# A change to a kernel

A Trainium2 kernel in Tile. Each change is traced through the code before it is run; then its result is given, and at the end why.

## The inputs

From the reference program:

~~~python
D_MODEL = 1024
BATCH = 1
SEQ = 256
DEPTH = 2
N_MEM = 256
N_Q_HEADS = 8
N_KV_HEADS = 2
HEAD_DIM = 64
Q_GROUP = N_Q_HEADS // N_KV_HEADS
WINDOW = 128
BLOCK = 128
ROT_DIM = HEAD_DIM // 4
ROPE_THETA = 500000.0
SSM_WIDTH = D_MODEL // 2
SSM_GROUP = 16
SSM_GROUPS = SSM_WIDTH // SSM_GROUP
SSM_STATE = 64
POOL_WINDOWS = (2, 4, 8, 16)
POOL_WIDTH = D_MODEL // 2
POOL_GROUP = POOL_WIDTH // len(POOL_WINDOWS)
X_HEADS = 4
X_HEAD_DIM = D_MODEL // X_HEADS
D_FF = 2816
N_EXPERTS = 8
TOP_K = 2
D_FF_EXPERT = 3584
N_BRANCHES = 3
Q_WIDTH = N_Q_HEADS * HEAD_DIM
KV_WIDTH = N_KV_HEADS * HEAD_DIM
ATTN_WIDTH = Q_WIDTH
SPLITS = (Q_WIDTH, Q_WIDTH + KV_WIDTH, Q_WIDTH + 2 * KV_WIDTH, Q_WIDTH + 2 * KV_WIDTH + SSM_WIDTH, Q_WIDTH + 2 * KV_WIDTH + SSM_WIDTH + POOL_WIDTH)
IN_WIDTH = SPLITS[-1] + N_BRANCHES * D_MODEL
DN_ALPHA = (2.0 * DEPTH) ** 0.25
DN_BETA = (8.0 * DEPTH) ** -0.25
N_DENSE = (DEPTH + 1) // 2
N_MOE = DEPTH // 2
LN_EPS = 1e-5
NEG_INF = -1e30
~~~

The reference program's inputs, by name, type and shape:

~~~text
x: float32 [1, 256, 1024]
mem: float32 [1, 256, 1024]
w_in: float32 [2, 1024, 4864]
b_gate: float32 [2, 3072]
attn_sinks: float32 [2, 8]
ssm_a_re: float32 [2, 32, 64]
ssm_a_im: float32 [2, 32, 64]
ssm_log_dt: float32 [2, 32]
ssm_b_re: float32 [2, 32, 64, 16]
ssm_b_im: float32 [2, 32, 64, 16]
ssm_c_re: float32 [2, 32, 16, 64]
ssm_c_im: float32 [2, 32, 16, 64]
ssm_d: float32 [2, 512]
ssm_w_glu: float32 [2, 512, 1024]
pool_w: float32 [2, 4, 128, 128]
pool_scale: float32 [2, 512]
w_br_attn: float32 [2, 512, 1024]
w_br_ssm: float32 [2, 512, 1024]
w_br_pool: float32 [2, 512, 1024]
w_o: float32 [2, 1024, 1024]
ln1_g: float32 [2, 1024]
ln1_b: float32 [2, 1024]
xa_wq: float32 [2, 1024, 1024]
xa_wkv: float32 [2, 1024, 2048]
xa_wo: float32 [2, 1024, 1024]
ln2_g: float32 [2, 1024]
ln2_b: float32 [2, 1024]
ffn_w_gu: float32 [1, 1024, 5632]
ffn_w_down: float32 [1, 2816, 1024]
moe_w_router: float32 [1, 1024, 8]
moe_b_router: float32 [1, 8]
moe_w_gu: float32 [1, 8, 1024, 7168]
moe_w_down: float32 [1, 8, 3584, 1024]
ln3_g: float32 [2, 1024]
ln3_b: float32 [2, 1024]
~~~

## The kernel

This version passes the check below. Parts that the changes do not touch are left out, as marked.

~~~python
import math
from contextlib import ExitStack
import numpy as np
import concourse.bass as bass
import concourse.tile as tile
from concourse import mybir
from concourse.bass import ds
from concourse._compat import with_exitstack
F32 = mybir.dt.float32
F32R = mybir.dt.float32r
I32 = mybir.dt.int32
AF = mybir.ActivationFunctionType
# ... lines 13 to 15 left out
P = 128
S = 256
D = 1024
KD = D // P
L = 2
CH = 2048
HC = 1024
# ... lines 23 to 25 left out
NT = 16
POOLW = (2, 4, 8, 16)
DFF = 2816
NFB = DFF // P
E = 8
# ... lines 31 to 52 left out
NCC = _o
# ... lines 54 to 75 left out
def _ws(w):
    k, n = w.shape
    a = w.reshape(k // P, P, n // P, P).transpose(1, 2, 0, 3).reshape(P, -1, CH)
    return a.transpose(1, 0, 2)
def _xs(w):
    k, n = w.shape
    a = w.reshape(k // P, P, n).transpose(1, 0, 2).reshape(P, -1, CH)
    return a.transpose(1, 0, 2)
def _pack_weights(d):
    out = []
    qperm = np.concatenate([np.concatenate([np.arange(HD) + HD * j, np.arange(HD) + HD * (4 + j)]) for j in range(4)])
    for l in range(L):
        w = d["w_in"][l]
        out.append(_ws(w[:, 768:1280]))
        out.append(_xs(w[:, 0:512][:, qperm]))
        out.append(_xs(w[:, 512:768]))
        out.append(_ws(w[:, 1280:1792]))
        wg = w[:, 1792:].reshape(D, 3, D)
        out.append(_ws(wg[:, 2]))
        out.append(_ws(d["w_br_pool"][l]))
        out.append(_ws(wg[:, 0]))
        out.append(_ws(wg[:, 1]))
        out.append(_ws(d["w_br_attn"][l][qperm]))
        wg = d["ssm_w_glu"][l].reshape(512, 2, 4, P).transpose(0, 2, 1, 3).reshape(512, 1024)
        out.append(_ws(wg))
# ... lines 101 to 108 stand in the diff
            out.append(_ws(wg))
            out.append(_xs(d["ffn_w_down"][0]))
    for e in range(E):
        wg = d["moe_w_gu"][0, e].reshape(KD, P, 2, NEB, 512).transpose(3, 2, 1, 0, 4)
        wg = wg.reshape(2 * NEB, P, KD, 512).reshape(2 * NEB, P, 2, CH).transpose(0, 2, 1, 3)
        out.append(wg.reshape(4 * NEB, P, CH))
        out.append(_xs(d["moe_w_down"][0, e]))
    return np.ascontiguousarray(np.concatenate(out, axis=0))
def _pack_params(d):
    r = np.zeros((L, P, NPC), np.float32)
    for l in range(L):
        def put(name, a):
            r[l, :, PC[name][0]:PC[name][1]] = a.reshape(P, -1)
        def st(a):
            return a.reshape(NT, P).T
        put("bg", d["b_gate"][l].reshape(24, P).T)
        put("psc", d["pool_scale"][l].reshape(4, P).T)
        put("dsk", d["ssm_d"][l].reshape(4, P).T)
        put("ar", st(d["ssm_a_re"][l]))
        put("ai", st(d["ssm_a_im"][l]))
        put("ldt", st(np.repeat(d["ssm_log_dt"][l][:, None], 64, axis=1)))
        put("snk", np.tile(d["attn_sinks"][l][None, :], (P, 1)))
        for nm, key, tr in (("bre", "ssm_b_re", False), ("bim", "ssm_b_im", False),
# ... lines 132 to 135 left out
            blk = np.zeros((NT, 2, 64, 2, 16), np.float32)
            a = a.reshape(NT, 2, 64, 16)
            blk[:, 0, :, 0] = a[:, 0]
            blk[:, 1, :, 1] = a[:, 1]
            put(nm, blk.reshape(NT, P, 32).transpose(1, 0, 2))
        put("pw", d["pool_w"][l].transpose(1, 0, 2))
    return r
# ... lines 143 to 162 stand in the diff
        if stop != "tap:" + name or lcur[0] != 0 or not cond:
            return
        n = int(np.prod(ap.shape[1:]))
        if ap.dtype != F32:
            ap = ap.bitcast(F32)
        dims = " ".join("abcd"[:len(ap.shape) - 1])
        if len(ap.shape) > 2:
            ap = ap.rearrange("p " + dims + " -> p (" + dims + ")")
# ... lines 171 to 177 stand in the diff
    cst = cp.tile([P, NCC], F32, name="cst")
    nc.sync.dma_start(cst, cst_in)
    def C(name):
        return cst[:, CC[name][0]:CC[name][1]]
    ident = C("id")
    def hi_of(dst, src, scale=1.0):
        A.activation(dst, src, AF.Copy, scale=scale)
    def lo_of(dst, src, hi):
        V.tensor_sub(dst, src, hi.bitcast(F32))
    pos = [0]
    def wnext(src=None):
        raw = fifo.tile([P, CH], F32, tag="raw", name="raw")
        if src is None:
            src = w_in[pos[0]]
            pos[0] += 1
        nc.sync.dma_start(raw, src)
        made = {}
        def get(c0, c1):
            h = c0 // HC
            if h not in made:
                hi = wsp.tile([P, HC], F32R, tag="whi", name="whi")
                lo = wsp.tile([P, HC], F32R, tag="wlo", name="wlo")
                r = raw[:, h * HC:(h + 1) * HC]
                hi_of(hi, r)
                lo_of(lo, r, hi)
                made[h] = (hi, lo)
            return [t[:, c0 - h * HC:c1 - h * HC] for t in made[h]]
        return get
    def mm3(ps, whi, wlo, xhi, xlo, first, last):
        T.matmul(ps, whi, xhi, start=first, stop=False)
        T.matmul(ps, whi, xlo, start=False, stop=False)
# ... lines 209 to 215 stand in the diff
        hi_of(hi, r3)
        lo_of(lo, r3, hi)
    def new_xt():
        return (xp.tile([P, KD, S], F32R, tag="xhi", name="xhi"),
                xp.tile([P, KD, S], F32R, tag="xlo", name="xlo"))
    def layer_norm(l, i, f, xt=True):
        with tc.tile_pool(name=f"ln{l}{i}", bufs=2, reuse_waits="tile") as lp:
            return layer_norm_in(l, i, f, xt, lp)
    def layer_norm_in(l, i, f, xt, lp):
        g = lp.tile([P, D], F32, name="lng", bufs=1)
        b = lp.tile([P, D], F32, name="lnb", bufs=1)
        nc.sync.dma_start(g, ln_in[l, 2 * i:2 * i + 1, :].to_broadcast([P, D]))
# ... lines 228 to 260 stand in the diff
    V.memset(halfpi, math.pi / 2)
    def ws_gemm(nob, kt, act, sink):
        per = 16 // kt
        w = None
        for ob in range(nob):
            if ob % per == 0:
                w = wnext()
            ps = psw.tile([P, 512], F32, tag="wk", name="ps")
# ... lines 269 to 272 left out
    def xs_step(accs, act, w, c0, k, nw, first, last):
        width = min(nw, 512)
        cols = [w(c0 + n * width, c0 + (n + 1) * width) for n in range(nw // width)]
        for m in range(2):
            ah = act[0][:, k, m * P:(m + 1) * P]
            al = act[1][:, k, m * P:(m + 1) * P]
            for n, (wh, wl) in enumerate(cols):
                T.matmul(accs[m][n], ah, wh, start=first, stop=False)
            for n, (wh, wl) in enumerate(cols):
                T.matmul(accs[m][n], ah, wl, start=False, stop=False)
            for n, (wh, wl) in enumerate(cols):
                T.matmul(accs[m][n], al, wh, start=False, stop=last)
    def xs_gemm(accs, act, kt, nw):
        w = None
        for k in range(kt):
            c0 = k * nw % CH
            if c0 == 0:
                w = wnext()
            xs_step(accs, act, w, c0, k, nw, k == 0, k == kt - 1)
# ... lines 292 to 303 stand in the diff
        V.scalar_tensor_tensor(r, n, -0.693359375, c, op0=ALU.mult, op1=ALU.add)
        V.scalar_tensor_tensor(r, n, 2.12194440e-4, r, op0=ALU.mult, op1=ALU.add)
        co = [1.0 / math.factorial(i) for i in range(9)]
        V.tensor_scalar(q, r, co[8], co[7], op0=ALU.mult, op1=ALU.add)
        for i in range(6, -1, -1):
            V.tensor_mul(q, q, r)
            V.tensor_scalar(q, q, co[i], None, op0=ALU.add)
# ... lines 311 to 317 stand in the diff
        return par
    def ssm_params(l, mp, par, b8, b4, b2):
        par2 = b8([P, NPC - NPK], F32, "par2")
        nc.sync.dma_start(par2, par_in[l, :, NPK:])
        def Q(name):
            if PC[name][0] < NPK:
# ... lines 324 to 338 stand in the diff
        V.scalar_tensor_tensor(rr, kk, -6.28125, th, op0=ALU.mult, op1=ALU.add)
        V.scalar_tensor_tensor(rr, kk, -0.0019350051879882812, rr, op0=ALU.mult, op1=ALU.add)
        V.scalar_tensor_tensor(rr, kk, -(TWO_PI - 6.28125 - 0.0019350051879882812), rr, op0=ALU.mult, op1=ALU.add)
        h, h2, sn, cs = t("s_h"), t("s_h2"), t("s_sn"), t("s_cs")
        V.tensor_scalar(h, rr, 0.5, None, op0=ALU.mult)
        V.tensor_mul(h2, h, h)
        sc = [(-1.0) ** i / math.factorial(2 * i + 1) for i in range(7)]
        cc = [(-1.0) ** i / math.factorial(2 * i) for i in range(8)]
        V.tensor_scalar(sn, h2, sc[6], sc[5], op0=ALU.mult, op1=ALU.add)
        for i in range(4, -1, -1):
            V.tensor_mul(sn, sn, h2)
            V.tensor_scalar(sn, sn, sc[i], None, op0=ALU.add)
        V.tensor_mul(sn, sn, h)
        V.tensor_scalar(cs, h2, cc[7], cc[6], op0=ALU.mult, op1=ALU.add)
# ... lines 353 to 355 left out
        are, aim, t1 = t("s_are"), t("s_aim"), t("s_t1")
        V.tensor_mul(aim, sn, cs)
        V.scalar_tensor_tensor(aim, aim, 2.0, r, op0=ALU.mult, op1=ALU.mult)
        V.tensor_mul(t1, sn, sn)
        V.tensor_scalar(t1, t1, -2.0, 1.0, op0=ALU.mult, op1=ALU.add)
        V.tensor_mul(are, t1, r)
        inv, num, fre, fim = t("s_inv"), t("s_num"), t("s_fre"), t("s_fim")
        V.tensor_mul(t1, Q("ar"), Q("ar"))
# ... lines 364 to 379 left out
        V.tensor_scalar(thi, tn, 65536.0, MAGIC, op0=ALU.mult, op1=ALU.add)
# ... lines 381 to 398 left out
        bt = []
        for i in range(4):
            ps = psa.tile([P, 512], F32, tag="acc", name="ps")
# ... lines 402 to 407 left out
        A.activation(nci.rearrange("p t c -> p (t c)"), Q("cim"), AF.Copy, scale=-1.0)
        cre = v3(Q("cre"))
        car = mp.tile([P, NT, 32], F32, name="car")
        nca = mp.tile([P, NT, 32], F32, name="nca")
        u = b2([P, NT, 32], "cm_u")
# ... lines 413 to 415 left out
        u = b2([P, NT, 32], "cm_u")
# ... lines 417 to 420 left out
        GP.memset(cb, 0.0)
        ps = psa.tile([P, 512], F32, tag="acc", name="ps")
        for i in range(NT):
            q, j = divmod(i, 4)
            o = ps[32 * j:32 * j + 32, 32 * q:32 * q + 32]
            T.matmul(o, bb[0][:, i, :], cre[:, i, :], start=True, stop=False, tile_position=(0, 32 * j))
            T.matmul(o, bb[1][:, i, :], nci[:, i, :], start=False, stop=True, tile_position=(0, 32 * j))
        for j in range(4):
            V.tensor_copy(cb[32 * j:32 * j + 32, :, 32 * j:32 * j + 32],
                          ps[32 * j:32 * j + 32, :P].rearrange("p (q c) -> p q c", q=4))
        bgh = mp.tile([P, 24], F32, name="bgh")
        V.tensor_scalar(bgh, Q("bg"), 0.5, None, op0=ALU.mult)
# ... lines 433 to 453 stand in the diff
            for m in range(2):
                A.copy(qkv[:, m, 0:512], accs[m][0])
                A.copy(qkv[:, m, 512:768], accs[m][1][:, :256])
                qk = qkv[:, m, 0:640].rearrange("p (h d) -> p h d", d=HD)
                t1, t2 = qk[:, :, 0:8], qk[:, :, 8:16]
                cs = C("cos")[:, m * 8:(m + 1) * 8].unsqueeze(1).to_broadcast([P, 10, 8])
                sn = C("sin")[:, m * 8:(m + 1) * 8].unsqueeze(1).to_broadcast([P, 10, 8])
                ra = wk2([P, 10, 8], "ra")
                rb = wk2([P, 10, 8], "rb")
                rc = wk2([P, 10, 8], "rc")
                V.tensor_mul(ra, t1, cs)
                V.tensor_mul(rb, t2, sn)
                V.tensor_sub(ra, ra, rb)
                V.tensor_mul(rb, t2, cs)
                V.tensor_mul(rc, t1, sn)
                V.tensor_add(t2, rb, rc)
                V.tensor_copy(t1, ra)
            up = b4([P, 4, S + 16], F32, "up")
            sa = b4([P, 4, S + 16], F32, "sa")
            sb = b4([P, 3, S + 16], F32, "sb")
            GP.memset(up[:, :, 0:16], 0.0)
            GP.memset(sa[:, :, 0:16], 0.0)
            GP.memset(sb[:, :, 0:16], 0.0)
            def up_sink(ob, ps):
                A.copy(up[:, ob, 16:], ps)
            ws_gemm(4, KD, xt, up_sink)
            V.tensor_add(sa[:, :, 16:], up[:, :, 16:], up[:, :, 15:S + 15])
            V.tensor_add(sb[:, :, 16:], sa[:, 1:4, 16:], sa[:, 1:4, 14:S + 14])
# ... lines 482 to 509 stand in the diff
            iota = C("iota")
            def ssm_half(hf):
                qs = (2 * hf, 2 * hf + 1)
                tabs = []
                for j in range(4):
                    ctab = wk.tile([P, 2, P], F32, tag="ctab", name="ctab", bufs=4)
                    stab = wk.tile([P, 2, P], F32, tag="stab", name="stab", bufs=4)
                    a = wk.tile([P, 2, P], F32, tag="ph_a", name="ph_a")
                    b = wk.tile([P, 2, P], F32, tag="ph_b", name="ph_b")
                    for tt, q in enumerate(qs):
                        GP.tensor_scalar(a[:, tt, :], iota, sp["thi"][:, 4 * q + j:4 * q + j + 1], None, op0=ALU.mult)
                    GP.tensor_scalar(b, a, MAGIC, MAGIC, op0=ALU.add, op1=ALU.subtract)
                    GP.tensor_sub(a, a, b)
                    for tt, q in enumerate(qs):
                        GP.tensor_scalar(b[:, tt, :], iota, sp["tlo"][:, 4 * q + j:4 * q + j + 1], None, op0=ALU.mult)
                    GP.tensor_add(a, a, b)
                    GP.tensor_scalar(b, a, MAGIC, MAGIC, op0=ALU.add, op1=ALU.subtract)
                    GP.tensor_sub(a, a, b)
                    A.activation(b, a, AF.Abs)
                    A.activation(stab, a, AF.Sin, scale=SIN_SCALE)
                    A.activation(ctab, b, AF.Sin, scale=-SIN_SCALE, bias=halfpi)
                    tabs.append((ctab, stab))
                    tap('ctab', ctab, hf == 0 and j == 0)
                    tap('stab', stab, hf == 0 and j == 0)
                sts = []
                for j in range(4):
                    ps = psa.tile([P, 512], F32, tag="acc", name="ps")
# ... lines 537 to 560 left out
                    sst = wk.tile([P, 2, 2, P + 1], F32, tag="sst", name="sst", bufs=4)
                    GP.memset(sst[:, :, :, 0:1], 0.0)
                    n1 = wk2([P, 2, 2, P], "sm1")
                    n2 = wk2([P, 2, 2, P], "sm2")
# ... lines 565 to 568 left out
                    sts.append(sst)
                for tt, q in enumerate(qs):
                    py = psa.tile([P, 512], F32, tag="acc", name="py")
                    T.matmul(py[:, :P], sp["cb"][:, q, :], us[:, q, 0, :], start=True, stop=False,
                             skip_group_check=True)
                    for c in range(2):
                        for par_ in range(2):
                            w = (sp["car"], sp["nca"], sp["cre"], sp["nci"])[2 * par_ + c]
# ... lines 577 to 580 left out
                    ysb = wk2([P, 2, P], "ysb")
                    V.scalar_tensor_tensor(ysb, us[:, q], Q("dsk")[:, q:q + 1],
                                           py[:, :S].rearrange("p (r j) -> p r j", r=2), op0=ALU.mult, op1=ALU.add)
                    A.activation(yg[:, q, :].rearrange("p (j r) -> p r j", r=2), ysb, AF.Gelu_apprx_tanh)
            for hf in range(2):
                ssm_half(hf)
# ... lines 587 to 593 stand in the diff
                    T.transpose(ps[:, j * P:(j + 1) * P], qkv[:, m, j * P:(j + 1) * P], ident)
                A.copy(qt[:, :, m * P:(m + 1) * P], ps.rearrange("p (j t) -> p j t", j=4))
            ps = psa.tile([P, 512], F32, tag="acc", name="ps")
# ... lines 597 to 604 stand in the diff
                nhb = 512 // kn
                pts = []
                for a in range(2):
                    s_sb = b4([P, 4, kn], F32, "att_s")
                    mx = sm.tile([P, 4], F32, tag="mx", name="mx")
                    for hb in range(4 // nhb):
                        ps = psa.tile([P, 512], F32, tag="acc", name="ps")
                        pv = ps.rearrange("p (h s) -> p h s", h=nhb)
                        for hh in range(nhb):
                            j = hb * nhb + hh
                            T.matmul(pv[:, hh, :], qt[64 * a:64 * a + 64, j, n * P:(n + 1) * P],
                                     kt_[64 * a:64 * a + 64, 0:kn], start=True, stop=True)
# ... lines 617 to 619 left out
                    snk = Q("snk")[:, 4 * a:4 * a + 4]
                    mm_ = sm.tile([P, 4], F32, tag="mm_", name="mm_")
                    nm = sm.tile([P, 4], F32, tag="nm", name="nm")
                    es_ = sm.tile([P, 4], F32, tag="es_", name="es_")
                    den = sm.tile([P, 4], F32, tag="den", name="den")
                    V.scalar_tensor_tensor(mm_, mx, 0.125, snk, op0=ALU.mult, op1=ALU.max)
                    V.tensor_scalar(nm, mm_, -1.0, None, op0=ALU.mult)
                    V.tensor_sub(es_, snk, mm_)
                    A.activation(es_, es_, AF.Exp)
# ... lines 629 to 633 left out
                    for h in range(4):
                        V.tensor_scalar(s_sb[:, h, :], s_sb[:, h, :], den[:, h:h + 1], None, op0=ALU.mult)
                    pt = b4([P, 4, n + 1, P], F32, "att_pt")
                    for hb in range(4 // nhb):
                        ps = psa.tile([P, 512], F32, tag="acc", name="ps")
                        for hh in range(nhb):
                            for b in range(n + 1):
                                c = (hh * (n + 1) + b) * P
                                T.transpose(ps[:, c:c + P], s_sb[:, hb * nhb + hh, b * P:(b + 1) * P], ident)
                        A.copy(pt[:, hb * nhb:(hb + 1) * nhb].rearrange("p h b t -> p (h b t)"), ps)
                    pts.append(pt)
                po = psa.tile([P, 512], F32, tag="acc", name="po")
                for a in range(2):
                    for j in range(4):
                        for b in range(n + 1):
                            T.matmul(po[64 * a:64 * a + 64, j * P:(j + 1) * P],
                                     qkv[:, b, 640 + 64 * a:640 + 64 * a + 64], pts[a][:, j, b, :],
                                     start=(b == 0), stop=(b == n))
                p3 = po.rearrange("p (j t) -> p j t", j=4)
                hi_of(o_hi[:, :, n * P:(n + 1) * P], p3)
                lo_of(o_lo[:, :, n * P:(n + 1) * P], p3, o_hi[:, :, n * P:(n + 1) * P])
# ... lines 655 to 660 stand in the diff
                    A.activation(gt[:, ob, :], ps, AF.Tanh, scale=0.5, bias=sp["bgh"][:, 8 * idx + ob:8 * idx + ob + 1])
                ws_gemm(8, KD, xt, sink)
                return gt
            def branch(gt, act, first):
                def sink(ob, ps):
# ... lines 666 to 672 stand in the diff
            gt = gates(2)
            mg = b8([P, 8, S], F32, "mg")
            branch(gt, (u_hi, u_lo), True)
# ... lines 676 to 697 stand in the diff
                                       op0=ALU.mult, op1=ALU.subtract)
            ws_gemm(8, 4, (y_hi, y_lo), glu_sink)
            branch(gt1, (h_hi, h_lo), False)
            tap('mg', mg)
            tap('hh', h_hi)
            g_hi = b8([P, 8, S], F32R, "g_hi")
            g_lo = b8([P, 8, S], F32R, "g_lo")
            for ob in range(8):
# ... lines 706 to 733 stand in the diff
                den = sm.tile([P, 4], F32, tag="xden", name="xden")
                for hb in range(2):
                    ps = psa.tile([P, 512], F32, tag="acc", name="ps")
                    pv = ps.rearrange("p (h s) -> p h s", h=2)
                    for hh in range(2):
                        h = 2 * hb + hh
                        for k in range(2):
                            T.matmul(pv[:, hh, :], qt[:, 2 * h + k, m * P:(m + 1) * P], kt_[:, 2 * h + k, :],
                                     start=(k == 0), stop=(k == 1))
                    V.tensor_reduce(mx[:, 2 * hb:2 * hb + 2], pv, axis=AX.X, op=ALU.max)
                    nm = sm.tile([P, 2], F32, tag="xnm", name="xnm")
                    V.tensor_scalar(nm, mx[:, 2 * hb:2 * hb + 2], -0.0625, None, op0=ALU.mult)
                    for hh in range(2):
                        h = 2 * hb + hh
                        A.activation(s_sb[:, h, :], pv[:, hh, :], AF.Exp, bias=nm[:, hh:hh + 1], scale=0.0625,
                                     accum_out=den[:, h:h + 1])
                V.reciprocal(den, den)
                for h in range(4):
                    V.tensor_scalar(s_sb[:, h, :], s_sb[:, h, :], den[:, h:h + 1], None, op0=ALU.mult)
                for b in range(2):
                    ps = psa.tile([P, 512], F32, tag="acc", name="ps")
# ... lines 755 to 762 stand in the diff
                for c in range(2):
                    for b in range(2):
                        T.matmul(pv[:, c, :], vv[:, b, (2 * h + c) * P:(2 * h + c + 1) * P], pt[:, b, h, :],
                                 start=(b == 0), stop=(b == 1))
                hs = o_hi[:, 2 * h:2 * h + 2, :]
                hi_of(hs, pv)
# ... lines 769 to 774 stand in the diff
            mp = es.enter_context(tc.tile_pool(name="ff", bufs=2, reuse_waits="tile"))
            base = pos[0]
            accs = acc4()
            hs = {}
            par = load_par(l + 1, sc)
            sp = ssm_params(l + 1, sc, par, *[lambda sh, *a, i=i: mp.tile(sh, F32, tag=f"sp{i}", name=a[-1], bufs=(1, 4, 1)[i])
                                         for i in range(3)])
            def down(i):
                w = wnext(w_in[base + NFB + i])
                act = hs.pop(i)
                for kk in range(2):
                    xs_step(accs, act, w, kk * D, kk, D, i == 0 and kk == 0, i == NFB // 2 - 1 and kk == 1)
            for hb in range(NFB):
                w = wnext(w_in[base + hb])
                ps = psw.tile([P, 512], F32, tag="wk", name="ps")
                for gu in range(2):
                    for k in range(KD):
                        c = (gu * KD + k) * P
                        mm3(ps[:, gu * S:(gu + 1) * S], *w(c, c + P), xt[0][:, k, :], xt[1][:, k, :],
                            k == 0, k == KD - 1)
                if hb % 2 == 0:
                    hh = mp.tile([P, 2, S], F32R, tag="hh", name="hh", bufs=3)
                    hl = mp.tile([P, 2, S], F32R, tag="hl", name="hl", bufs=3)
                    hs[hb // 2] = (hh, hl)
                hh, hl = hs[hb // 2]
                sl = mp.tile([P, S], F32, tag="sl", name="sl")
                A.activation(sl, ps[:, :S], AF.Silu)
                h = mp.tile([P, S], F32, tag="h", name="h")
                V.tensor_mul(h, sl, ps[:, S:])
                hi_of(hh[:, hb % 2, :], h)
                lo_of(hl[:, hb % 2, :], h, hh[:, hb % 2, :])
# ... lines 806 to 810 left out
    def moe(l, xt):
        with ExitStack() as es:
            mp = es.enter_context(tc.tile_pool(name="moe", bufs=1, reuse_waits="tile"))
            wk = es.enter_context(tc.tile_pool(name="moew", bufs=2, reuse_waits="tile"))
            psg = es.enter_context(tc.tile_pool(name="mpg", bufs=4, space=PSUM))
            psd = es.enter_context(tc.tile_pool(name="mpd", bufs=2, space=PSUM))
            pst = es.enter_context(tc.tile_pool(name="mpt", bufs=2, space=PSUM))
            wr = mp.tile([P, KD, E], F32, name="wr")
            nc.sync.dma_start(wr.rearrange("p k e -> p (k e)"), wr_in)
            br = mp.tile([P, E], F32, name="br")
# ... lines 821 to 834 left out
            sh = [P, 2, E]
            sh4 = [P, 2, E, E]
            def t(name, s=sh):
                return mp.tile(s, F32, name=name)
# ... lines 839 to 887 left out
            acc = mp.tile([P, 2, D], F32, name="macc")
            GP.memset(acc, 0.0)
            iota = C("iota")
            def prepare(slot_col):
# ... lines 892 to 900 left out
                for i, src in enumerate((xn_hi, xn_lo)):
                    for kq in range(2):
# ... lines 903 to 907 left out
                        dst = xg[i][:, 4 * kq:4 * kq + 4, :].rearrange("p k t -> p (k t)")
# ... lines 909 to 913 left out
            def gate_up(xg, src):
# ... lines 915 to 934 left out
                p3 = ps.rearrange("p (j t) -> p j t", j=4)
# ... lines 936 to 938 left out
            def down(pd, ht, nb, src):
                for c in range(2):
                    w = wnext(src(c))
                    for kk in range(2):
                        j = 2 * c + kk
                        st = nb == 0 and j == 0
# ... lines 945 to 950 left out
            def scatter(pd, pet, cw):
                y_hi = wk.tile([P, D], F32R, tag="myh", name="myh", bufs=1)
                y_lo = wk.tile([P, D], F32R, tag="myl", name="myl", bufs=1)
# ... lines 954 to 971 left out
            for e in range(E):
                xg, pet = nxt
                pd = None
                for nb in range(NEB):
# ... lines 976 to 981 left out
                    if nb == 0:
                        pd = [psd.tile([P, 512], F32, tag="dn", name="dn") for _ in range(2)]
# ... lines 984 to 992 left out
            with tc.If(n_max > P):
                with tc.For_i(0, E, 1) as i:
# ... lines 995 to 997 left out
                    s2 = wk.tile([P, 2, E], F32, tag="s2", name="s2", bufs=1)
                    c2 = wk.tile([P, 2, E], F32, tag="c2", name="c2", bufs=1)
                    se = wk.tile([P, 2], F32, tag="se", name="se", bufs=1)
                    ce = wk.tile([P, 2], F32, tag="ce", name="ce", bufs=1)
                    ohb = oh.unsqueeze(1).to_broadcast(sh)
# ... lines 1003 to 1008 left out
                    pd = [psd.tile([P, 512], F32, tag="dn", name="dn") for _ in range(2)]
                    for nb in range(NEB):
                        def src(off):
                            return lambda c: w_in[ds(base + off + c + i * NCE, 1)].rearrange("o p c -> (o p) c")
                        ht = gate_up(xg, src(4 * nb))
                        down(pd, ht, nb, src(4 * NEB + 2 * nb))
                    scatter(pd, pet, lambda m: ce[:, m:m + 1])
            layer_norm(l, 2, lambda m, n: acc[:, m, n * 512:(n + 1) * 512], xt=False)
            for m in range(2):
                nc.sync.dma_start(out[m * P:(m + 1) * P, :], x[:, m, :])
    dense = ExitStack()
# ... lines 1020 to 1026 stand in the diff
        dense.close()
    for l in range(L):
        lcur[0] = l
        if l == 0:
# ... lines 1031 to 1043 stand in the diff
            scp = tc.tile_pool(name="sc1", bufs=1, reuse_waits="tile")
            sc = scp.__enter__()
            xt, sp, par = ffn(l, xt, sc)
            if stop == "f0":
# ... lines 1048 to 1054 stand in the diff
    packed = _pack(inputs)
    nc = _bacc.Bacc("TRN2", target_bir_lowering=False, num_devices=1)
    arrays, args = {}, []
    for name in _INS:
        a = packed[name]
        arrays[f"in_{name}"] = a
        args.append(nc.dram_tensor(f"in_{name}", a.shape, mybir.dt.from_np(a.dtype), kind="ExternalInput").ap())
    args.append(nc.dram_tensor("out_0", (S, D), F32, kind="ExternalOutput").ap())
    with tile.TileContext(nc) as tc:
        tile_trunk(tc, *args)
    r = _run(nc, [arrays], core_ids=[0])
    return np.asarray(r.results[0]["out_0"]).reshape(1, S, D)
~~~

## The check

Each version is built for the chip and then run in the instruction-level simulator with its race detector on. The run must end, and the outputs must be finite and agree with the reference within bounds. A version can fail by a data race, a semaphore race, a deadlock, NaN or inf, wrong values, a read of memory that it has not written, or a refusal by the build. The simulator fills memory that was never written with NaN and refuses most reads of bytes that still belong to an earlier tile. Tile gives a tile its slot at its first write; tiles of one tag take their slots in the order in which the code first writes them, while other ready work may be reordered; a deadlock over slots is found when the kernel is built.

## Change 1, to the kernel above

~~~diff
--- before.py
+++ after.py
@@ -101,8 +101,9 @@
         out.append(_ws(d["w_br_ssm"][l]))
         out.append(_xs(d["w_o"][l]))
         out.append(_ws(d["xa_wkv"][l][:, :D]))
-        out.append(_xs(d["xa_wkv"][l][:, D:]))
         out.append(_ws(d["xa_wq"][l]))
+        out.append(_xs(d["xa_wkv"][l][:, D:D + 512]))
+        out.append(_xs(d["xa_wkv"][l][:, D + 512:]))
         out.append(_xs(d["xa_wo"][l]))
         if l == 0:
             wg = d["ffn_w_gu"][0].reshape(D, 2, NFB, P).transpose(0, 2, 1, 3).reshape(D, 2 * DFF)
@@ -143,20 +144,21 @@
 def _pack(inputs):
     d = {k: np.asarray(v) for k, v in inputs.items()}
     kt = lambda a: np.ascontiguousarray(a.reshape(S, KD, P).transpose(2, 1, 0).reshape(P, KD * S))
+    ln = np.stack([np.stack([d[f"ln{i}_{c}"][l] for i in (1, 2, 3) for c in "gb"]) for l in range(L)])
     return {
         "x": np.ascontiguousarray(d["x"][0].reshape(2, P, D).transpose(1, 0, 2).reshape(P, 2 * D)),
         "xt": kt(d["x"][0]),
         "memt": kt(d["mem"][0]),
         "w": _pack_weights(d),
         "par": _pack_params(d),
-        "ln": np.ascontiguousarray(np.stack([np.stack([d[f"ln{i}_{c}"][l] for i in (1, 2, 3) for c in "gb"])
-                                             for l in range(L)])),
+        "ln": np.ascontiguousarray(ln),
+        "lnt": np.ascontiguousarray(ln.reshape(L * 6, KD, P).transpose(2, 0, 1).reshape(P, L * 6 * KD)),
         "wr": np.ascontiguousarray(d["moe_w_router"][0].reshape(KD, P, E).transpose(1, 0, 2).reshape(P, KD * E)),
         "br": np.ascontiguousarray(np.tile(d["moe_b_router"][0][None, :], (P, 1))),
         "cst": _constants(),
     }
 @with_exitstack
-def tile_trunk(ctx, tc, x_in, xt_in, memt_in, w_in, par_in, ln_in, wr_in, br_in, cst_in, out, stop=None):
+def tile_trunk(ctx, tc, x_in, xt_in, memt_in, w_in, par_in, ln_in, lnt_in, wr_in, br_in, cst_in, out, stop=None):
     nc = tc.nc
     lcur = [0]
     def tap(name, ap, cond=True):
@@ -171,7 +173,7 @@
         nc.sync.dma_start(out.rearrange("(p r) d -> p (r d)", p=P)[:ap.shape[0], :n], ap)
     V, A, T, GP = nc.vector, nc.scalar, nc.tensor, nc.gpsimd
     cp = ctx.enter_context(tc.tile_pool(name="cp", bufs=1))
-    fifo = ctx.enter_context(tc.tile_pool(name="fifo", bufs=4))
+    fifo = ctx.enter_context(tc.tile_pool(name="fifo", bufs=3))
     wsp = ctx.enter_context(tc.tile_pool(name="wsp", bufs=3))
     xp = ctx.enter_context(tc.tile_pool(name="xp", bufs=1))
     sm = ctx.enter_context(tc.tile_pool(name="sm", bufs=2))
@@ -209,7 +211,7 @@
         T.matmul(ps, wlo, xhi, start=False, stop=last)
     x = xp.tile([P, 2, D], F32, name="x")
     nc.sync.dma_start(x.rearrange("p m d -> p (m d)"), x_in)
-    def split_dma(src, pool, hi, lo):
+    def split_dma(src, hi, lo):
         raw = fifo.tile([P, CH], F32, tag="raw", name="raw")
         nc.sync.dma_start(raw, src)
         r3 = raw.rearrange("p (k t) -> p k t", k=KD)
@@ -228,33 +230,47 @@
         nc.sync.dma_start(b, ln_in[l, 2 * i + 1:2 * i + 2, :].to_broadcast([P, D]))
         if xt:
             xhi, xlo = new_xt()
+        gt = lnt[:, l, 2 * i, :]
+        bt = lnt[:, l, 2 * i + 1, :]
+        ys = []
         for m in range(2):
             y = lp.tile([P, D], F32, tag="lny", name="lny")
+            ys.append(y)
+            st = sm.tile([P, 2, 6], F32, tag="bst", name="bst")
             for n in range(2):
                 V.scalar_tensor_tensor(y[:, n * 512:(n + 1) * 512], x[:, m, n * 512:(n + 1) * 512], ALPHA,
                                        f(m, n), op0=ALU.mult, op1=ALU.add)
-            st = sm.tile([P, 2, 6], F32, tag="bst", name="bst")
-            for n in range(2):
                 V.bn_stats(st[:, n, :], y[:, n * 512:(n + 1) * 512])
             mv = sm.tile([P, 2], F32, tag="bmv", name="bmv")
             V.bn_aggr(mv, st)
             rs = sm.tile([P, 1], F32, tag="brs", name="brs")
             ve = sm.tile([P, 1], F32, tag="bve", name="bve")
+            nb = sm.tile([P, 1], F32, tag="bnb", name="bnb")
             V.tensor_scalar(ve, mv[:, 1:2], EPS, None, op0=ALU.add)
             GP.tensor_tensor(rs, ve, mhalf, op=ALU.pow)
-            V.tensor_scalar(y, y, mv[:, 0:1], rs, op0=ALU.subtract, op1=ALU.mult)
-            V.tensor_mul(y, y, g)
-            V.tensor_add(x[:, m, :], y, b)
+            V.scalar_tensor_tensor(nb, mv[:, 0:1], -1.0, rs, op0=ALU.mult, op1=ALU.mult)
+            for n in range(2):
+                A.activation(y[:, n * 512:(n + 1) * 512], y[:, n * 512:(n + 1) * 512], AF.Identity, scale=rs, bias=nb)
             if xt:
                 for q in range(2):
                     pt = psa.tile([P, 512], F32, tag="acc", name="pt")
                     for k in range(4):
-                        T.transpose(pt[:, k * P:(k + 1) * P], x[:, m, (4 * q + k) * P:(4 * q + k + 1) * P], ident)
-                    p3 = pt.rearrange("p (k t) -> p k t", k=4)
+                        T.transpose(pt[:, k * P:(k + 1) * P], y[:, (4 * q + k) * P:(4 * q + k + 1) * P], ident)
+                    xf = lp.tile([P, 4, P], F32, tag="lnx", name="lnx")
+                    for k in range(4):
+                        kk = 4 * q + k
+                        A.activation(xf[:, k, :], pt[:, k * P:(k + 1) * P], AF.Identity, scale=gt[:, kk:kk + 1],
+                                     bias=bt[:, kk:kk + 1])
                     hs = xhi[:, 4 * q:4 * q + 4, m * P:(m + 1) * P]
-                    hi_of(hs, p3)
-                    lo_of(xlo[:, 4 * q:4 * q + 4, m * P:(m + 1) * P], p3, hs)
+                    hi_of(hs, xf)
+                    lo_of(xlo[:, 4 * q:4 * q + 4, m * P:(m + 1) * P], xf, hs)
+        E_ = GP if xt else V
+        for m in range(2):
+            E_.tensor_mul(ys[m], ys[m], g)
+            E_.tensor_add(x[:, m, :], ys[m], b)
         return (xhi, xlo) if xt else None
+    lnt = cp.tile([P, L, 6, KD], F32, name="lnt")
+    nc.sync.dma_start(lnt.rearrange("p l c k -> p (l c k)"), lnt_in)
     mhalf = cp.tile([P, 1], F32, name="mhalf")
     GP.memset(mhalf, -0.5)
     halfpi = cp.tile([P, 1], F32, name="halfpi")
@@ -292,12 +308,9 @@
     def acc4():
         t = [[psa.tile([P, 512], F32, tag="acc", name="acc") for _ in range(2)] for _ in range(2)]
         return t
-    def exact_exp(dst, src, shape, pool):
-        n = pool.tile(shape, F32, tag="ee_n", name="ee_n")
-        r = pool.tile(shape, F32, tag="ee_r", name="ee_r")
-        q = pool.tile(shape, F32, tag="ee_q", name="ee_q")
-        c = pool.tile(shape, F32, tag="ee_c", name="ee_c")
-        ni = pool.tile(shape, I32, tag="ee_i", name="ee_i")
+    def exact_exp(dst, src, t):
+        n, r, q, c, w = (t() for _ in range(5))
+        ni = w.bitcast(I32)
         V.tensor_scalar(c, src, -104.0, 89.0, op0=ALU.max, op1=ALU.min)
         V.tensor_scalar(n, c, 1.4426950408889634, MAGIC, op0=ALU.mult, op1=ALU.add)
         V.tensor_scalar(n, n, MAGIC, None, op0=ALU.subtract)
@@ -311,7 +324,7 @@
         V.tensor_scalar(n, n, 127.0, 0.0, op0=ALU.add, op1=ALU.max)
         V.tensor_scalar(n, n, 255.0, 8388608.0, op0=ALU.min, op1=ALU.mult)
         V.tensor_copy(ni, n)
-        V.tensor_mul(dst, q, ni.bitcast(F32))
+        V.tensor_mul(dst, q, w)
     def load_par(l, mp):
         par = mp.tile([P, NPK], F32, name="par")
         nc.sync.dma_start(par, par_in[l, :, 0:NPK])
@@ -324,15 +337,18 @@
                 return par[:, PC[name][0]:PC[name][1]]
             return par2[:, PC[name][0] - NPK:PC[name][1] - NPK]
         sh = [P, NT]
-        def t(name):
-            return mp.tile(sh, F32, name=name)
+        tmps = b8([P, 40, NT], F32, "tmps")
+        ntmp = [0]
+        def t(name=None):
+            ntmp[0] += 1
+            return tmps[:, ntmp[0] - 1, :]
         dt = t("s_dt")
-        exact_exp(dt, Q("ldt"), sh, mp)
+        exact_exp(dt, Q("ldt"), t)
         er, th = t("s_er"), t("s_th")
         V.tensor_mul(er, dt, Q("ar"))
         V.tensor_mul(th, dt, Q("ai"))
         r = t("s_r")
-        exact_exp(r, er, sh, mp)
+        exact_exp(r, er, t)
         kk, rr = t("s_k"), t("s_rr")
         V.tensor_scalar(kk, th, 1.0 / TWO_PI, MAGIC, op0=ALU.mult, op1=ALU.add)
         V.tensor_scalar(kk, kk, MAGIC, None, op0=ALU.subtract)
@@ -433,21 +449,26 @@
         return dict(bgh=bgh, r2=r2, thi=thi, tlo=tlo, bt=bt, cre=cre, nci=nci, car=car, nca=nca, cb=cb)
     def mixer(l, xt, sc, sp, par):
         with ExitStack() as es:
-            mp = es.enter_context(tc.tile_pool(name=f"mp{l}", bufs=1, reuse_waits="tile"))
+            wb = es.enter_context(tc.tile_pool(name=f"wb{l}", bufs=1, reuse_waits="tile"))
+            wag = tc.tile_pool(name=f"wa{l}", bufs=2, reuse_waits="tile", side="right")
+            wk = wag.__enter__()
             def Q(name):
                 return par[:, PC[name][0]:PC[name][1]]
-            wk = es.enter_context(tc.tile_pool(name=f"mw{l}", bufs=2, reuse_waits="tile"))
             def b4(shape, dt, name):
-                return wk.tile(shape, dt, tag="b4", name=name, bufs=9)
+                return wk.tile(shape, dt, tag="b4", name=name, bufs=5)
+            def act(shape, dt, name):
+                return wb.tile(shape, dt, tag="act", name=name, bufs=5)
             def b8(shape, dt, name):
-                return wk.tile(shape, dt, tag="b8", name=name, bufs=3)
+                return wb.tile(shape, dt, tag="b8", name=name, bufs=3)
             def wk2(shape, name):
-                return wk.tile(shape, F32, tag="t2", name=name, bufs=5)
+                return wk.tile(shape, F32, tag="t2", name=name, bufs=4)
+            def wk1(name):
+                return wb.tile([P, S], F32, tag="t1", name=name, bufs=4)
             us = b4([P, 4, 2, P], F32, "us")
             def us_sink(ob, ps):
                 V.tensor_copy(us[:, ob], ps.rearrange("p (j r) -> p r j", r=2))
             ws_gemm(4, KD, xt, us_sink)
-            qkv = mp.tile([P, 2, 768], F32, name="qkv")
+            qkv = wk.tile([P, 2, 768], F32, name="qkv", bufs=1)
             accs = acc4()
             xs_gemm([[accs[m][0]] for m in range(2)], xt, KD, 512)
             xs_gemm([[accs[m][1][:, :256]] for m in range(2)], xt, KD, 256)
@@ -482,28 +503,26 @@
             V.tensor_add(sa[:, 2:4, 16:], sb[:, 1:3, 16:], sb[:, 1:3, 12:S + 12])
             V.tensor_add(sb[:, 2:3, 16:], sa[:, 3:4, 16:], sa[:, 3:4, 8:S + 8])
             fin = [sa[:, 0], sb[:, 0], sa[:, 2], sb[:, 2]]
-            pd = b4([P, 4, S], F32, "pd")
             inv = C("inv").rearrange("p (g t) -> p g t", g=4)
             for g in range(4):
-                V.scalar_tensor_tensor(pd[:, g, 16:], fin[g][:, 32:], 1.0 / POOLW[g], up[:, g, 32:],
-                                       op0=ALU.mult, op1=ALU.subtract)
                 hd = wk2([P, 16], "hd")
                 V.tensor_mul(hd, fin[g][:, 16:32], inv[:, g, :])
-                V.tensor_sub(pd[:, g, 0:16], hd, up[:, g, 16:32])
-            u_hi = b4([P, 4, S], F32R, "u_hi")
-            u_lo = b4([P, 4, S], F32R, "u_lo")
+                V.tensor_sub(up[:, g, 16:32], hd, up[:, g, 16:32])
+                V.scalar_tensor_tensor(up[:, g, 32:], fin[g][:, 32:], 1.0 / POOLW[g], up[:, g, 32:],
+                                       op0=ALU.mult, op1=ALU.subtract)
+            u_hi = act([P, 4, S], F32R, "u_hi")
+            u_lo = act([P, 4, S], F32R, "u_lo")
             for g in range(4):
                 ps = psa.tile([P, 512], F32, tag="acc", name="ps")
-                T.matmul(ps[:, :S], Q("pw")[:, g * P:(g + 1) * P], pd[:, g, :], start=True, stop=True)
+                T.matmul(ps[:, :S], Q("pw")[:, g * P:(g + 1) * P], up[:, g, 16:], start=True, stop=True)
                 pcs = Q("psc")[:, g:g + 1]
                 A.activation(u_hi[:, g, :], ps[:, :S], AF.Copy, scale=pcs)
                 V.scalar_tensor_tensor(u_lo[:, g, :], ps[:, :S], pcs, u_hi[:, g, :].bitcast(F32),
                                        op0=ALU.mult, op1=ALU.subtract)
             tap('uh', u_hi)
-            tap('pd', pd)
             if sp is None:
                 sp = ssm_params(l, sc, par, b8, b4, wk2)
-            yg = b4([P, 4, S], F32, "yg")
+            yg = act([P, 4, S], F32, "yg")
             tap('r2', sp['r2'])
             tap('thi', sp['thi'])
             tap('tlo', sp['tlo'])
@@ -587,7 +606,7 @@
             tap('yg', yg)
             tap('us', us)
             qt = b4([P, 4, S], F32, "qt")
-            kt_ = mp.tile([P, S], F32, name="kt_")
+            kt_ = wk.tile([P, S], F32, name="kt_", bufs=1)
             for m in range(2):
                 ps = psa.tile([P, 512], F32, tag="acc", name="ps")
                 for j in range(4):
@@ -597,8 +616,8 @@
             for m in range(2):
                 T.transpose(ps[:, m * P:(m + 1) * P], qkv[:, m, 512:640], ident)
             A.copy(kt_, ps[:, :S])
-            o_hi = b4([P, 4, S], F32R, "o_hi")
-            o_lo = b4([P, 4, S], F32R, "o_lo")
+            o_hi = act([P, 4, S], F32R, "o_hi")
+            o_lo = act([P, 4, S], F32R, "o_lo")
             for n in range(2):
                 kn = P * (n + 1)
                 msk = C("m0") if n == 0 else C("m1")
@@ -655,6 +674,7 @@
             tap('oh', o_hi)
             tap('ol', o_lo)
             tap('qkv', qkv)
+            wag.__exit__(None, None, None)
             def gates(idx):
                 gt = b8([P, 8, S], F32, "gate")
                 def sink(ob, ps):
@@ -666,7 +686,7 @@
                     if first:
                         V.scalar_tensor_tensor(mg[:, ob, :], gt[:, ob, :], 1.0, ps, op0=ALU.add, op1=ALU.mult)
                     else:
-                        t = wk2([P, S], "brt")
+                        t = wk1("brt")
                         V.scalar_tensor_tensor(t, gt[:, ob, :], 1.0, ps, op0=ALU.add, op1=ALU.mult)
                         V.tensor_add(mg[:, ob, :], mg[:, ob, :], t)
                 ws_gemm(8, 4, act, sink)
@@ -676,22 +696,22 @@
             gt = gates(0)
             gt1 = gates(1)
             branch(gt, (o_hi, o_lo), False)
-            y_hi = b4([P, 4, S], F32R, "y_hi")
-            y_lo = b4([P, 4, S], F32R, "y_lo")
+            y_hi = act([P, 4, S], F32R, "y_hi")
+            y_lo = act([P, 4, S], F32R, "y_lo")
             for q in range(4):
                 hi_of(y_hi[:, q, :], yg[:, q, :])
                 lo_of(y_lo[:, q, :], yg[:, q, :], y_hi[:, q, :])
-            h_hi = b4([P, 4, S], F32R, "h_hi")
-            h_lo = b4([P, 4, S], F32R, "h_lo")
+            h_hi = act([P, 4, S], F32R, "h_hi")
+            h_lo = act([P, 4, S], F32R, "h_lo")
             hold = []
             def glu_sink(ob, ps):
                 if ob % 2 == 0:
                     hold.append(ps)
                     return
                 j = ob // 2
-                th = wk2([P, S], "glt")
+                th = wk1("glt")
                 A.activation(th, ps, AF.Tanh, scale=0.5)
-                gv = wk2([P, S], "glv")
+                gv = wk1("glv")
                 V.scalar_tensor_tensor(gv, th, 1.0, hold.pop(), op0=ALU.add, op1=ALU.mult)
                 hi_of(h_hi[:, j, :], gv, 0.5)
                 V.scalar_tensor_tensor(h_lo[:, j, :], gv, 0.5, h_hi[:, j, :].bitcast(F32),
@@ -706,28 +726,22 @@
                 hi_of(g_hi[:, ob, :], mg[:, ob, :], 0.5)
                 V.scalar_tensor_tensor(g_lo[:, ob, :], mg[:, ob, :], 0.5, g_hi[:, ob, :].bitcast(F32),
                                        op0=ALU.mult, op1=ALU.subtract)
+            kvg = tc.tile_pool(name=f"kv{l}", bufs=1, reuse_waits="tile", side="right")
+            kv = kvg.__enter__()
+            m_hi = kv.tile([P, KD, S], F32R, name="m_hi")
+            m_lo = kv.tile([P, KD, S], F32R, name="m_lo")
+            split_dma(memt_in, m_hi, m_lo)
             accs = acc4()
             xs_gemm(accs, (g_hi, g_lo), KD, D)
-        return layer_norm(l, 0, lambda m, n: accs[m][n])
-    def cross(l, get_xt):
+        return layer_norm(l, 0, lambda m, n: accs[m][n]), kvg, kv, m_hi, m_lo
+    def cross(l, xt, kvg, mp, m_hi, m_lo):
         with ExitStack() as es:
-            mp = es.enter_context(tc.tile_pool(name=f"xa{l}", bufs=1, reuse_waits="tile"))
             wk = es.enter_context(tc.tile_pool(name=f"xw{l}", bufs=2, reuse_waits="tile"))
-            m_hi = mp.tile([P, KD, S], F32R, name="m_hi")
-            m_lo = mp.tile([P, KD, S], F32R, name="m_lo")
-            split_dma(memt_in, mp, m_hi, m_lo)
             kt_ = mp.tile([P, KD, S], F32, name="xkt")
             ws_gemm(8, KD, (m_hi, m_lo), lambda ob, ps: A.copy(kt_[:, ob, :], ps))
-            vv = mp.tile([P, 2, D], F32, name="xvv")
-            accs = acc4()
-            xs_gemm(accs, (m_hi, m_lo), KD, D)
-            for m in range(2):
-                for n in range(2):
-                    A.copy(vv[:, m, n * 512:(n + 1) * 512], accs[m][n])
-            xt = get_xt()
-            qt = mp.tile([P, KD, S], F32, name="xqt")
+            qt = wk.tile([P, KD, S], F32, name="xqt", bufs=1)
             ws_gemm(8, KD, xt, lambda ob, ps: A.copy(qt[:, ob, :], ps))
-            pt = mp.tile([P, 2, 4, S], F32, name="xpt")
+            pt = wk.tile([P, 2, 4, S], F32, name="xpt", bufs=1)
             for m in range(2):
                 s_sb = wk.tile([P, 4, S], F32, tag="xs", name="xs")
                 mx = sm.tile([P, 4], F32, tag="xmx", name="xmx")
@@ -755,8 +769,14 @@
                     for h in range(4):
                         T.transpose(ps[:, h * P:(h + 1) * P], s_sb[:, h, b * P:(b + 1) * P], ident)
                     A.copy(pt[:, b, :, m * P:(m + 1) * P], ps.rearrange("p (h t) -> p h t", h=4))
-            o_hi = mp.tile([P, KD, S], F32R, name="xo_hi")
-            o_lo = mp.tile([P, KD, S], F32R, name="xo_lo")
+            vv = mp.tile([P, 2, D], F32, name="xvv")
+            for n in range(2):
+                va = [psa.tile([P, 512], F32, tag="acc", name="acc") for _ in range(2)]
+                xs_gemm([[va[0]], [va[1]]], (m_hi, m_lo), KD, 512)
+                for m in range(2):
+                    A.copy(vv[:, m, n * 512:(n + 1) * 512], va[m])
+            o_hi = wk.tile([P, KD, S], F32R, name="xo_hi", bufs=1)
+            o_lo = wk.tile([P, KD, S], F32R, name="xo_lo", bufs=1)
             for h in range(4):
                 ps = psa.tile([P, 512], F32, tag="acc", name="ps")
                 pv = ps.rearrange("p (c t) -> p c t", c=2)
@@ -769,6 +789,7 @@
                 lo_of(o_lo[:, 2 * h:2 * h + 2, :], pv, hs)
             accs = acc4()
             xs_gemm(accs, (o_hi, o_lo), KD, D)
+        kvg.__exit__(None, None, None)
         return layer_norm(l, 1, lambda m, n: accs[m][n])
     def ffn(l, xt, sc):
         with ExitStack() as es:
@@ -1020,7 +1041,7 @@
     psa = dense.enter_context(tc.tile_pool(name="psa", bufs=5, space=PSUM))
     psw = dense.enter_context(tc.tile_pool(name="psw", bufs=3, space=PSUM))
     xt = new_xt()
-    split_dma(xt_in, xp, *xt)
+    split_dma(xt_in, *xt)
     def finish():
         for m in range(2):
             nc.sync.dma_start(out[m * P:(m + 1) * P, :], x[:, m, :])
@@ -1031,13 +1052,13 @@
             scp = tc.tile_pool(name="sc0", bufs=1, reuse_waits="tile")
             sc, sp = scp.__enter__(), None
             par = load_par(0, sc)
-        xt = mixer(l, xt, sc, sp, par)
+        xt, *kv = mixer(l, xt, sc, sp, par)
         scp.__exit__(None, None, None)
         if (stop or "").startswith("tap:"):
             return dense.close()
         if stop == f"m{l}":
             return finish()
-        xt = cross(l, lambda: xt)
+        xt = cross(l, xt, *kv)
         if stop == f"c{l}":
             return finish()
         if l == 0:
@@ -1048,7 +1069,7 @@
                 return finish()
     dense.close()
     moe(L - 1, xt)
-_INS = ["x", "xt", "memt", "w", "par", "ln", "wr", "br", "cst"]
+_INS = ["x", "xt", "memt", "w", "par", "ln", "lnt", "wr", "br", "cst"]
 def kernel(**inputs):
     import concourse.bacc as _bacc
     from concourse.bass_utils import run_bass_kernel_spmd as _run
~~~

### Trace

**Step 1. The hunks in order.**
- `_pack_weights`: `xa_wq` moves before the V half of `xa_wkv`, and that half becomes two `_xs` pieces 512 wide.
- `_pack`, signature, `_INS`: a new input `lnt`.
- `fifo` goes from 4 to 3 bufs. `split_dma` loses `pool`.
- `layer_norm_in`: normalisation moves to ScalarE, `y` is transposed instead of `x`, new tag `lnx`, new tile `nb`, and gamma and beta are applied to `x` at the end on GP or V.
- `exact_exp`: temporaries come from a callable, with an int view of `w`.
- `ssm_params`: `tmps = b8([P, 40, NT], ...)`, and `t()` slices it.
- `mixer`: pools `wb` (left) and `wa` (right); tags b4 (5), act (5), b8 (3), t2 (4), t1 (4). `pd` is folded into `up`.
- `mixer` end and `cross`: the `kv` pool opens early; V is computed after the softmax; several tiles move to `wk`.

**Step 2. Does the weight stream match its consumers?** `cross` consumes K by `ws_gemm(8, KD, ...)`. With `per = 16 // 8 = 2`, that is 4 chunks. Q takes 4 more. V then runs `xs_gemm(..., KD, 512)` twice. There `c0 = k * 512 % 2048` is 0 at k=0 and k=4, giving 2 chunks per call. `_xs` of a 1024x512 matrix gives 8*512/2048 = 2 chunks. The packed order K, Q, V0, V1, `xa_wo` agrees, and the total of 4 V chunks is unchanged, so `base` in `ffn` and the MoE offsets keep their meaning. In `xs_step`, width is 512 and `cols` has one entry, matching `[[va[0]], [va[1]]]`.

**Step 3. `lnt` layout.** `ln.reshape(12, KD, P).transpose(2, 0, 1)` puts element k*128+p of row l*6+c at [p, l, c, k]. The kernel reads `lnt[:, l, 2 * i, :]` for gamma and the next row for beta. After the transposes, the partition of block kk is feature kk*128+p, so `gt[:, kk:kk + 1]` is the right scalar. The tile is created and loaded after the `def`, but before the first call of `layer_norm`.

**Step 4. LayerNorm arithmetic and slots.** `nb` = -mean*rs, and Identity gives rs*y - mean*rs, which is the normalised value. Both `lny` tiles live to the end, in 2 bufs. `x[:, m, :]` is written only after the f(m, n) additions have read it. GP touches only `ys`, `g`, `b` and `x`, all SBUF. In PSUM, four accumulators are held and `pt` takes the fifth `acc` slot; m=0's two accumulators free after their reads. This closes.

**Step 5. Pooling in place.** For each g, `hd` reads `fin[g][:, 16:32]`, then `up[:, g, 16:32]` becomes hd - up, and then columns 32 onward are replaced elementwise. The sums in `sa` and `sb` were made earlier from the old `up`, and no other g reads this row. The matmul reads `up[:, g, 16:]`, 256 columns. Correct.

**Step 6. Tag act, 5 slots.** First writes come in the order u_hi, u_lo, yg, o_hi, o_lo, y_hi, y_lo, h_hi, h_lo. y_hi and y_lo can take the slots of the u pair, read last by the first branch, which is earlier code. h_hi and h_lo can take two of the slots of yg, o_hi and o_lo: `lo_of(y_lo...)` is yg's last reader, and the o pair is read last by `branch(gt, (o_hi, o_lo), False)`. There is no cycle.

**Step 7. Tag b4, 5 slots.** us, up, sa and sb take four. Does `ssm_params` at l=0 find enough? The `ffn` call grants its b4 only 4 slots, and after pooling only `us` is held here, leaving 4. In attention, qt plus two att_s and two att_pt make 5, with `us` finished. This closes. Nothing printed uses `wk` after `wag.__exit__`.

**Step 8. Do par2 and tmps both get slots in every caller?** `ssm_params` now reads:
`par2 = b8([P, NPC - NPK], F32, "par2")` and
`tmps = b8([P, 40, NT], F32, "tmps")`.
At l=0, b8 is the mixer's tag with bufs=3, so par2 takes slot 0 and tmps slot 1.
For layer 1, `ffn` calls it with
`*[lambda sh, *a, i=i: mp.tile(sh, F32, tag=f"sp{i}", name=a[-1], bufs=(1, 4, 1)[i]) for i in range(3)]`.
The first lambda, i=0, is b8: tag `sp0`, bufs `(1, 4, 1)[0]` = 1. The diff does not touch this call. So par2 and tmps share one slot there.

**Step 9. Running it.** par2 is first written by `nc.sync.dma_start(par2, par_in[l, :, NPK:])` and takes the only slot of `sp0`. The first write to tmps is the first instruction of `exact_exp(dt, Q("ldt"), t)`:
`V.tensor_scalar(c, src, -104.0, 89.0, ...)`, where c is a slice of tmps. It needs the slot par2 holds. par2 is released only after all its readers. Could they all precede this? Every printed `Q(...)` read in `ssm_params` is at or after this instruction: `Q("ldt")` in it, then `Q("ar")`, `Q("ai")`, `Q("cim")`, `Q("cre")`, `Q("bg")`.

Which names lie past NPK is on unseen lines. Still, par2 holds the columns past NPK, and any one used by these reads pins it. Those reads in turn need values made in tmps, or sit behind it in VectorE's in-order stream. If `ldt` itself is in par2, the instruction waits for its own completion. The cycle is: tmps's first write waits on par2's release, and par2's release waits on readers at or behind that write.

**Step 10. Did the old code have this?** Before, `t(name)` was `mp.tile(sh, F32, name=name)` on `sc`, with a separate tag per name, and the `ee_*` tiles were on `sc` too. Among printed lines par2 was the sole b8 user, so bufs=1 sufficed. The new tile is exactly the second user.

**Step 11. Other places.** With `fifo` at 3, each wnext chunk is split into hi/lo and dropped, and no printed consumer holds four. `kv` opens on the right after `wa` has left it and closes in `cross` after use. `m_hi` and `m_lo` are written by `split_dma` before `cross` reads them. Visible `t()` calls stay under 40, though some are on omitted lines. Whether `thi` and `tlo` come from `t()`, and so would outlive the `ff` pool at layer 1, is also on omitted lines. SBUF totals cannot be formed from the printed part.

**Step 12. Weighing.** The one-slot tag `sp0` with two simultaneously live tiles holds on every schedule and is met while the kernel is being built. The possible lifetime trouble with `thi` would come later. The forecast is a slot deadlock found at build, in the layer 1 parameters inside `ffn`.

Verdict before the run: it deadlocks (chance of passing: 4 in 100).

### Result

The version deadlocked.

~~~text
DeadlockException: Deadlock detected!
Tile sst_6899 (needed by I-6900, InstMemset from kernel.py::581) is waiting for a slot of tag 'sst' (without tag= or offset=, a tile's tag is its name) of pool 'wa1' (bufs=4); all of that tag's slots are held by sst_6681, sst_6709, sst_6737, sst_6765.
Tile tmps_4011 (needed by I-4012, InstTensorScalarPtr from kernel.py::314) is waiting for a slot of tag 'sp0' of pool 'ff' (bufs=1); all of that tag's slots are held by par2_4009.
Tile raw_4817 (needed by I-4818, InstDMACopy from kernel.py::195) is waiting for a slot of tag 'raw' (without tag= or offset=, a tile's tag is its name) of pool 'fifo' (bufs=3); all of that tag's slots are held by raw_4651, raw_4685, raw_4752.
Tile whi_4669 (needed by I-4671, InstActivation from kernel.py::186) is waiting for a slot of tag 'whi' (without tag= or offset=, a tile's tag is its name) of pool 'wsp' (bufs=3); all of that tag's slots are held by whi_4487, whi_4503, whi_4653.
If the tiles on a line above must be live at the same time, raise bufs= for their tag or give some of them another tag.
  line 1084, in kernel: with tile.TileContext(nc) as tc:
~~~

## Trying a fix

Steps 8 and 9 found this fault: the message's tmps_4011 waits at line 314 for tag sp0 of pool ff, bufs=1, held by par2_4009. The temporaries need a slot apart from par2; pool sc also outlives ff, should r2, thi or tlo likely be slices.

~~~diff
--- before.py
+++ after.py
@@ -338,5 +338,5 @@
             return par2[:, PC[name][0] - NPK:PC[name][1] - NPK]
         sh = [P, NT]
-        tmps = b8([P, 40, NT], F32, "tmps")
+        tmps = mp.tile([P, 40, NT], F32, name="tmps")
         ntmp = [0]
         def t(name=None):
~~~

With tmps in pool sc, par2 is again the only printed user of sp0, so the wait is gone at its root; r2, thi and tlo also last into the layer 1 mixer. The cost is 2,560 bytes per partition in sc, where the old separate temporaries lay, while the printed mixer tags and fifo together shrink by about as much. The waits for sst, raw and whi should follow from the first. Left-out consumers with three fifo slots, or more than 40 slices, remain a risk. Chance of passing: 82 in 100.

The patched version passed the check.

The run confirms that the build now orders the kernel and the simulator accepts it; the patched version was not run on a chip. The patch cures the fault for the check. It gives up placing the temporaries in `b8`: 2,560 bytes per partition stay in `sc` until that pool closes. A second `sp0` slot in `ffn` is another place to mend. That `r2`, `thi` or `tlo` are slices was a guess at left-out lines.

## Why change 1 failed

A tile gets its slot at its first write, and while every slot of its tag is held that write waits for a release, which comes only after the holder's last reader. The check's description gives the first part of the rule, that the slot comes at the first write. Before the change, the temporaries had tags of their own in `sc`, so `par2` was the only printed tile that `ssm_params` took from `b8`, and one slot was enough.

On a chip. The build stops while the instructions are being ordered, so no program exists and nothing reaches a chip.

The trace in hindsight. Steps 8 and 9 decided it, by following the caller in `ffn` to `bufs=(1, 4, 1)[i]`. One sentence in step 9 is too wide: "Those reads in turn need values made in tmps, or sit behind it in VectorE's in-order stream". `A.activation(nci..., Q("cim"), AF.Copy, scale=-1.0)` runs on ScalarE and needs neither. Nor is a place behind that write in VectorE's code order enough, because other ready work may be reordered while the kernel is built: `V.tensor_scalar(bgh, Q("bg"), 0.5, None, op0=ALU.mult)` needs nothing from `tmps`. A read of `par2` closes the cycle if it needs a value or a place in `tmps`, as the reads that feed the arithmetic do. Which names lie in `par2` rested on left-out lines.

The doubt in step 11 over `thi` and `tlo` outliving `ff` stays open: the patched version takes `tmps` from `sc`, which lasts into the layer 1 mixer, so its run does not test it. Step 4 is wrong to say that GP touches only `ys`, `g`, `b` and `x`: `GP.tensor_tensor(rs, ve, mhalf, op=ALU.pow)` also touches `rs`, `ve` and `mhalf`. Those are SBUF tiles too, so its conclusion holds.

To carry over. When a helper that takes its allocators as arguments gains a second tile from one of them, check the `bufs` behind that argument at every call, including calls outside the diff, and whether the first tile still has readers that depend on the second or are its first write.
